# A change to a kernel

A Trainium2 kernel in Tile. Each change is traced through the code before it is run; then its result is given, and at the end why.

## The inputs

From the reference program:

~~~python
D_MODEL = 1024
BATCH = 1
SEQ = 256
DEPTH = 2
N_EVEN = (DEPTH + 1) // 2
N_ODD = DEPTH // 2
POOL_WINDOWS = (2, 4, 8, 16)
POOL_GROUPS = 4
POOL_WIDTH = D_MODEL // 2
POOL_GDIM = POOL_WIDTH // POOL_GROUPS
SGU_GROUPS = 4
SGU_WIDTH = D_MODEL // 2
SGU_GDIM = SGU_WIDTH // SGU_GROUPS
SGU_CHUNK = 128
EVEN_IN = POOL_WIDTH + 2 * SGU_WIDTH
EVEN_MIX = POOL_WIDTH + SGU_WIDTH
NSA_HEADS = 8
NSA_KV_GROUPS = 2
NSA_HPG = NSA_HEADS // NSA_KV_GROUPS
NSA_HEAD_DIM = 64
NSA_WIDTH = NSA_HEADS * NSA_HEAD_DIM
NSA_KV_WIDTH = NSA_KV_GROUPS * NSA_HEAD_DIM
CMP_BLOCK = 32
CMP_STRIDE = 16
CMP_HIDDEN = 128
SEL_BLOCK = 64
SEL_TOPK = 16
WINDOW = 512
Q_BLOCK = 128
FORCE_SCORE = 1.0e4
ROPE_THETA = 500000.0
ROPE_DIM = NSA_HEAD_DIM // 4
RET_HEADS = 4
RET_HEAD_DIM = 128
RET_WIDTH = RET_HEADS * RET_HEAD_DIM
RET_CHUNK = 128
RET_THETA = 10000.0
ODD_IN = NSA_WIDTH + 6 * NSA_KV_WIDTH + 3 * NSA_HEADS + 4 * RET_WIDTH
ODD_MIX = NSA_WIDTH + RET_WIDTH
NEG_INF = -1.0e30
N_MOD = 9
def setup_inputs(seed=0):
    out = dict(first_inputs(seed))
    for name, value in second_inputs(seed + 1).items():
        if name != "x":
            out[name + "_2"] = value
    return out
def setup_inputs(seed=0):
    import zlib
    import numpy as np
    out = dict(_drawn_inputs(seed))
    spreads = {}
    factors = {'ev_sgu_ln_g': 2.706,
     'ev_sgu_ln_b': 6.956,
     'od_cmp_k_pos': 8.0,
     'norm_g_2': 4.208,
     'da_subln_2': 8.0,
     'ga_q_norm_2': 8.0,
     'ga_k_norm_2': 8.0}
    for name, (base, spread) in spreads.items():
        noise = np.random.default_rng([zlib.crc32(name.encode()), seed]).standard_normal(out[name].shape)
        drawn = base * np.exp(spread * noise) if base else spread * noise
        out[name] = __import__('jax').numpy.asarray(drawn.astype(out[name].dtype))
    for name, factor in factors.items():
        out[name] = (out[name] * factor).astype(out[name].dtype)
    return out
~~~

## The kernel

This version passes the check below. Parts that the changes do not touch are left out, as marked.

~~~python
import math
from contextlib import contextmanager
import numpy as np
import concourse.bass as bass
import concourse.tile as tile
from concourse import mybir
F32 = mybir.dt.float32
F32R = mybir.dt.float32r
I32 = mybir.dt.int32
AF = mybir.ActivationFunctionType
ALU = mybir.AluOpType
AX = mybir.AxisListType
PSUM = bass.MemoryType.PSUM
P = 128
D = 1024
KD = D // P
T = 256
F = 2816
# ... lines 19 to 34 stand in the diff
        self.bufs = {**psum, **sbuf}
        with tc.tile_pool(name=name + "_p", bufs=1, space=PSUM, reuse_waits="tile") as pp, \
# ... lines 37 to 50 stand in the diff
            tag = self.bufs[tag]
        pool = self.pp if tag in self.psum else self.sb
# ... lines 53 to 69 stand in the diff
        mm(out, lh, rl, start=False, stop=False)
        mm(out, ll, rh, start=False, stop=last)
    def bcast(self, tag, name, row, n):
        t = self.t(tag, (P, n), name="bc")
        self.nc.sync.dma_start(t, self.a[name][row:row + 1, :n].to_broadcast([P, n]))
        return t
    def rstd(self, ss, n, scale, eps):
        nc = self.nc
        m = self.st(n)
        nc.vector.tensor_scalar(m, ss, scale, eps, op0=ALU.mult, op1=ALU.add)
# ... lines 80 to 103 stand in the diff
        res = []
        for _ in range(KD):
            if two:
                res.append((self.t("xt", dt=F32R, name="xh"), self.t("xt", dt=F32R, name="xl")))
# ... lines 108 to 124 stand in the diff
                    for tt in range(2):
                        nc.tensor.transpose(ps[:, k, tt * P:tt * P + P], sc[tt][:, (k0 + k) * P:(k0 + k + 1) * P], self.ident)
                for k in range(2):
                    kk = k0 + k
                    hi, lo = res[kk]
                    if two:
                        hi, lo = hi[:, si * T:si * T + T], lo[:, si * T:si * T + T]
                    if bcol is None:
                        nc.scalar.activation(hi, ps[:, k], AF.Copy, scale=acol(kk))
                        nc.vector.scalar_tensor_tensor(lo, ps[:, k], acol(kk), hi.bitcast(F32), op0=ALU.mult, op1=ALU.subtract)
                    else:
                        full = self.t("full", (P, T))
                        nc.scalar.activation(full, ps[:, k], AF.Identity, scale=acol(kk), bias=bcol(kk))
                        nc.vector.tensor_copy(hi, full)
                        nc.vector.tensor_tensor(lo, full, hi.bitcast(F32), op=ALU.subtract)
        return res
    def split_t(self, src, ntt, tag, out):
# ... lines 142 to 144 left out
        for k in range(KD):
# ... lines 146 to 149 left out
            hi, lo = t[:, :n], t[:, n:]
# ... lines 151 to 157 left out
        nc.scalar.activation(t, g, AF.Tanh, scale=0.5)
# ... lines 159 to 163 left out
    def parts(self, tag, h, n):
        nc = self.nc
        hh = self.t(tag, dt=F32R, name="hh")[:, :n]
        nc.scalar.copy(hh, h)
# ... lines 168 to 179 stand in the diff
        for f in range(NF):
            ps = self.t("gu", (P, 2, T))
            for j, src in enumerate((gate(f), up(f))):
                w = self.weight(src, 8)
                for k in range(KD):
                    self.mm3(ps[:, j], w[0][:, k], w[1][:, k], xt[k][0], xt[k][1], k == 0, k == KD - 1)
# ... lines 186 to 197 stand in the diff
            hh, hl = parts
            for tt in range(4):
                s = slice(tt * P, tt * P + P)
                self.mm3(acc[tt], hh[:, s], hl[:, s], w[0][:, f % 2], w[1][:, f % 2], f == 0, f == NF - 1)
        for f in range(NF):
            ps = [self.t("gu") for _ in range(2)]
            wt = [self.weight(src, 8) for src in (gate(f), up(f))]
            for h in ((slice(0, T), slice(T, 2 * T)) if f < 2 else (slice(0, 2 * T),)):
                for j in range(2):
                    for k in range(KD):
                        self.mm3(ps[j][:, h], wt[j][0][:, k], wt[j][1][:, k], xt[k][0][:, h], xt[k][1][:, h], k == 0, k == KD - 1)
            hid.append(self.hidden("hid", ps[0], ps[1], 512))
            parts = self.parts("tmp", hid[-1], 512)
            if acc is None:
                acc = [self.t("acc", name="y0") for _ in range(4)]
            if prev:
                lower(*prev)
# ... lines 215 to 220 stand in the diff
        held = []
        for f in range(NF):
            parts = self.parts("tmp" if f < tail else "hid", hid[f], 512)
            if f % 2 == 0:
                w = self.weight(down(1, f // 2), 2)
            if f < tail:
# ... lines 227 to 232 stand in the diff
            s = slice(tt * P, tt * P + P)
            for f, parts, w in held:
                self.mm3(acc1[tt], parts[0][:, s], parts[1][:, s], w[0][:, f % 2], w[1][:, f % 2], False, f == NF - 1)
        return [[acc[tt], acc1[tt]] for tt in range(4)]
    def project(self, xt, tts, w, n, ps, tail=0):
        for _ in self.project_steps(xt, tts, w, n, ps, tail):
            pass
    def project_steps(self, xt, tts, w, n, ps, tail=0):
        wts = []
# ... lines 242 to 247 left out
        for kp in range(q - tail):
# ... lines 249 to 253 left out
        for kp in range(q - tail, q):
# ... lines 255 to 261 left out
    def project_streams(self, xt, w, ps):
        wts = [None] * 4
        for s in range(2):
            banks = ps(s)
            for kp in range(KD // 2):
                if s == 0:
                    wts[kp] = self.weight(w(kp), 2)
                for kk in range(2):
                    k = 2 * kp + kk
                    for i in range(2):
                        c = slice((2 * s + i) * P, (2 * s + i) * P + P)
                        self.mm3(banks[i], xt[k][0][:, c], xt[k][1][:, c], wts[kp][0][:, kk], wts[kp][1][:, kk], k == 0, k == KD - 1)
            yield s, banks
# ... lines 275 to 279 left out
    def setup(self):
        nc, a, cp = self.nc, self.a, self.cp
        self.x = []
        for tt in range(4):
            self.x.append(cp.tile([P, D], F32, name=f"x{tt}"))
        for tt in range(2):
# ... lines 286 to 288 left out
        self.cols = cp.tile([P, NCOL], F32, name="cols")
# ... lines 290 to 292 left out
        self.mhalf = cp.tile([P, 8], F32, name="mhalf")
        nc.vector.memset(self.mhalf, -0.5)
    def col(self, base):
        return lambda k: self.cols[:, base + k:base + k + 1]
    def rope_tables(self):
        nc, a = self.nc, self.a
        pos_i = self.cp.tile([P, 2], I32, name="pos_i")
        nc.sync.dma_start(pos_i, a["positions"])
        pos = self.st(2)
        nc.vector.tensor_copy(pos, pos_i)
        inv = self.t("rope", (P, 72), name="inv")
        nc.sync.dma_start(inv, a["inv_freq"].to_broadcast([P, 72]))
        self.cos = self.cp.tile([P, 2, 72], F32, name="cos")
        self.sin = self.cp.tile([P, 2, 72], F32, name="sin")
        two_pi = 2 * math.pi
        c1 = 6.28125
        c2 = float(np.float32(math.floor((two_pi - c1) * 2 ** 22) / 2 ** 22))
        c3 = float(np.float32(two_pi - c1 - c2))
        magic = 1.5 * 2 ** 23
        pi = float(np.nextafter(np.float32(math.pi), np.float32(0)))
        ang = self.t("rope", (P, 2, 72), name="ang")
        for tt in range(2):
            nc.vector.tensor_scalar(ang[:, tt], inv, pos[:, tt:tt + 1], None, op0=ALU.mult)
        n = self.t("rope", (P, 2, 72), name="n")
        nc.vector.tensor_scalar(n, ang, 1.0 / two_pi, magic, op0=ALU.mult, op1=ALU.add)
        nc.vector.tensor_single_scalar(n, n, magic, op=ALU.subtract)
        for c in (c1, c2, c3):
            nc.vector.scalar_tensor_tensor(ang, n, -c, ang, op0=ALU.mult, op1=ALU.add)
        nc.vector.tensor_scalar(ang, ang, pi, -pi, op0=ALU.min, op1=ALU.max)
        nc.scalar.activation(self.sin, ang, AF.Sin)
        m = self.t("rope", (P, 2, 72), name="m")
        nc.vector.tensor_single_scalar(m, ang, -1.0, op=ALU.mult)
        nc.vector.tensor_tensor(ang, ang, m, op=ALU.max)
# ... lines 326 to 394 stand in the diff
                                        gc[:, 4 * h:4 * h + 4].unsqueeze(2).to_broadcast([P, 4, P]), op=ALU.mult)
                ps = self.t(tag, name="gps")
                nc.tensor.matmul(ps, self.ones, d.rearrange("p a b -> p (a b)"), start=True, stop=True)
                nc.scalar.copy(g[:, h * 512:h * 512 + 512], ps)
            out.append(g)
        return out
    def gelu2(self, out, x, n):
        nc = self.nc
        s = self.t("gl")[:, :n]
        nc.scalar.activation(s, x, AF.Square)
        nc.vector.tensor_scalar(s, s, 0.044715, 1.0, op0=ALU.mult, op1=ALU.add)
        nc.vector.tensor_mul(s, s, x)
        nc.scalar.activation(s, s, AF.Tanh, scale=math.sqrt(2 / math.pi))
# ... lines 408 to 414 stand in the diff
        self.project(xt, range(2), lambda kp: a["ev_w_in_x"][0, kp], 512, pa)
        lng, lnb = self.bcast("row", "sgu_ln", 0, 512), self.bcast("row", "sgu_ln", 1, 512)
        vn = []
        for tt in range(2):
            v = self.t("av", name="v")
# ... lines 420 to 440 left out
        sb = self.t("cst", (1, 512), name="sgu_b")
        nc.sync.dma_start(sb, a["sgu_b"])
        av = []
        for tt in range(2):
# ... lines 445 to 457 left out
        def pool_out(g, d):
# ... lines 459 to 461 left out
            sc = self.cols[:, C_PSCALE + g:C_PSCALE + g + 1]
# ... lines 463 to 465 left out
        yt = []
        for c in range(4):
# ... lines 468 to 477 left out
            last = d
        yt.append(pool_out(3, last))
        for g in range(4):
            gs = slice(g * P, g * P + P)
            ps = self.t("gu", name="mps")[:, :T]
            for tt in range(2):
                o = ps[:, tt * P:tt * P + P]
                nc.tensor.matmul(o, vn[tt][:, gs], ws[:, g], start=True, stop=False)
                nc.tensor.matmul(o, self.ones[:1], sb[:, gs], start=False, stop=True)
            y = self.t("df", (P, T), name="yb")
            nc.vector.scalar_tensor_tensor(y, ut[g], 0.5, ps, op0=ALU.mult, op1=ALU.mult)
            t = self.t("yt", dt=F32R, name="yhl")
# ... lines 490 to 495 stand in the diff
        nc = self.nc
        xv = x.rearrange("p (h w) -> p h w", w=width)
        x1, x2 = xv[:, :, :half], xv[:, :, half:2 * half]
        c = self.cos[:, tt, base:base + half].unsqueeze(1).to_broadcast([P, heads, half])
        s = self.sin[:, tt, base:base + half].unsqueeze(1).to_broadcast([P, heads, half])
        n = heads * half
        t = [self.t("rt", (P, T))[:, :n].rearrange("p (h w) -> p h w", w=half) for _ in range(3)]
        nc.vector.tensor_tensor(t[0], x1, s, op=ALU.mult)
        nc.gpsimd.tensor_tensor(t[1], x2, s, op=ALU.mult)
        nc.vector.tensor_tensor(t[2], x2, c, op=ALU.mult)
        nc.vector.tensor_tensor(x1, x1, c, op=ALU.mult)
        nc.vector.tensor_tensor(x1, x1, t[1], op=ALU.subtract)
# ... lines 508 to 514 stand in the diff
            yield from self.project_steps(xt, range(2), lambda kp: a["od_w_in"][i, kp], n, ps)
            z[name] = []
            for tt in range(2):
                t = self.t("L", name="z" + name)[:, :n]
                nc.scalar.activation(t, ps[tt][:, :n], AF.Copy, scale=scale)
                z[name].append(t)
# ... lines 521 to 539 left out
        for tt in range(2):
# ... lines 541 to 543 left out
        for tt in range(2):
            self.rope_half(z["q"][tt], 8, 64, 8, 64, tt)
        chunk(2, "wg", 280)
        for tt in range(2):
# ... lines 548 to 551 left out
        kt = [[self.t("L", (P, 2, T), name="kt") for _ in range(2)] for _ in range(2)]
# ... lines 553 to 557 left out
        qt = []
        def keys_t():
# ... lines 560 to 564 left out
            for i in range(2):
                t = self.t("L", (P, 2, T), name="qt")
                for j in range(2):
                    hp = 2 * i + j
# ... lines 569 to 572 left out
        def compress(i):
            c0 = i * P
            ps = pair_t(z["kv"], slice(c0, c0 + P))
            src = []
# ... lines 577 to 630 left out
        for _ in range(2):
# ... lines 632 to 640 left out
        def scores_cmp(t):
            ts = slice(t * P, t * P + P)
            gate = z["wg"][t][:, 256:280].rearrange("p (h c) -> p h c", c=3)
# ... lines 644 to 658 left out
            pc = self.t("A", (P, 8, 32), name="pc")
# ... lines 660 to 662 left out
        def values_cmp(t):
            pc = state["pc", t]
# ... lines 665 to 671 left out
        def scores(t, h):
            nk = t + 1
            ts = slice(t * P, t * P + P)
            gate = z["wg"][t][:, 256:280].rearrange("p (h c) -> p h c", c=3)
# ... lines 676 to 721 left out
        for _ in ret:
# ... lines 723 to 728 left out
        for h in range(4):
            hs = slice(h * P, h * P + P)
# ... lines 731 to 741 left out
        for tt in range(2):
            po = self.t("o", (P, 4, P), name="po")
            mv = self.st(8)
            for h in range(4):
                hs = slice(h * P, h * P + P)
# ... lines 747 to 760 left out
        yt = self.split_t(lambda tt, k: (yc, yd)[k // 4][tt][:, k % 4 * P:k % 4 * P + P], 2, "tp", "xt")
# ... lines 762 to 765 left out
        ps = self.t("S", name="sps")[:, :nk]
        nc.tensor.matmul(ps, q, k, start=True, stop=True)
        nm, s = self.st(1), self.st(1)
        nc.vector.tensor_reduce(nm, ps, axis=AX.X, op=ALU.max, negate=True)
        p = self.t("A", name="p")[:, :nk]
        nc.scalar.activation(p, ps, AF.Exp, bias=nm, accum_out=s)
        return p, s
    def values(self, o, p, v, kts):
# ... lines 774 to 778 left out
        pT = self.t("A", (P, 4, P), name="pT")
        nc.scalar.copy(pT[:, :n], tps[:, :n])
        for j, kt in enumerate(kts):
            nc.tensor.matmul(o, pT[:, j], v(kt), start=j == 0, stop=j == n - 1)
    def da_mixer(self):
# ... lines 784 to 789 stand in the diff
        ls = self.st(2)
        nc.vector.tensor_reduce(ls, lp, axis=AX.X, op=ALU.add)
        le = self.st(2)
        nc.scalar.activation(le, ls, AF.Exp)
        nlam = self.t("nlam", (P, 1))
        nc.vector.tensor_tensor(nlam, le[:, 1:2], le[:, 0:1], op=ALU.subtract)
        nc.vector.tensor_single_scalar(nlam, nlam, 0.2, op=ALU.subtract)
# ... lines 797 to 810 stand in the diff
            w = self.weight(a["da_w_qk"][which, h], 8)
            for k in range(KD):
                self.mm3(ps, w[0][:, k], w[1][:, k], xt[k][0], xt[k][1], k == 0, k == KD - 1)
            z = self.t("rz", (P, T), name="z")
            zs = self.t("rz", (P, T), name="zs")
            scale = 0.125 if which == 0 else 1.0
# ... lines 817 to 833 left out
        po, s0s, probs, ys, yt = {}, {}, {}, {}, []
        def keys(qt):
            return (0, 1, 2, 3) if qt < 2 else (2, 3)
        def att_scores(h, qt):
            kts = keys(qt)
            k0, nk = kts[0] * P, len(kts) * P
# ... lines 840 to 844 left out
            nc.vector.scalar_tensor_tensor(c1, c1, s0, nlam, op0=ALU.mult, op1=ALU.mult)
            nc.vector.tensor_copy(s0s[h][:, qt:qt + 1], s0)
            nc.vector.scalar_tensor_tensor(p0, p1, c1, p0, op0=ALU.mult, op1=ALU.add)
            probs[h, qt] = p0
        def att_values(h, qt):
            if qt == 0:
# ... lines 851 to 862 stand in the diff
            m = self.st(4)
            nc.vector.scalar_tensor_tensor(m, ss, 1.0 / P, e, op0=ALU.mult, op1=ALU.add)
            r = self.st(4)
            nc.gpsimd.tensor_tensor(r, m, self.mhalf[:, :4], op=ALU.pow)
            nc.gpsimd.tensor_tensor(o, o, r.unsqueeze(2).to_broadcast([P, 4, P]), op=ALU.mult)
            ys[h] = o
        def transpose(h):
            o = ys.pop(h)
            ps = self.t("tp", name="tps")
            for tt in range(4):
                nc.tensor.transpose(ps[:, tt * P:tt * P + P], o[:, tt], self.ident)
            hi, lo = self.t("yt", dt=F32R, name="yh"), self.t("yt", dt=F32R, name="yl")
            nc.scalar.activation(hi, ps, AF.Copy, scale=sub)
            nc.vector.scalar_tensor_tensor(lo, ps, sub, hi.bitcast(F32), op0=ALU.mult, op1=ALU.subtract)
            yt.append((hi, lo))
# ... lines 878 to 880 left out
        for n in range(len(seq) + 1):
            if n < len(seq):
                h, qt = seq[n]
                att_scores(h, qt)
                if h < 7 and qt in (0, 2):
                    project(h + 1, 1 if qt == 0 else 0)
            if n >= 1:
                h, qt = seq[n - 1]
                att_values(h, qt)
                if qt == 3:
# ... lines 891 to 899 stand in the diff
        nc = self.nc
        n = heads * w
        sv = src.rearrange("p (h w) -> p h w", w=w)
        t = self.t("z", name="rp")[:, :n]
        sw = src.rearrange("p (m two) -> p m two", two=2)
        tv = t.rearrange("p (m two) -> p m two", two=2)
        sb = cs[:, 1].rearrange("p (m two) -> p m two", two=2)
        hw = w // 2
        for i in range(2):
            nc.gpsimd.tensor_tensor(
                tv[:, :, i].rearrange("p (h m) -> p h m", m=hw), sw[:, :, 1 - i].rearrange("p (h m) -> p h m", m=hw),
                sb[:, :, i].unsqueeze(1).to_broadcast([P, heads, hw]), op=ALU.mult)
        nc.vector.tensor_tensor(out.rearrange("p (h w) -> p h w", w=w), sv, cs[:, 0].unsqueeze(1).to_broadcast([P, heads, w]), op=ALU.mult)
        nc.vector.tensor_tensor(out, out, t, op=ALU.add)
    def ga_mixer(self):
        nc, a = self.nc, self.a
        cs = self.t("cs", (P, 2, 2, P))
# ... lines 917 to 923 stand in the diff
            nc.scalar.copy(z, ps)
            zv = z.rearrange("p (h d) -> p h d", d=P)
            sq = self.t("z", name="sq")[:, :w]
            nc.gpsimd.tensor_tensor(sq, z, z, op=ALU.mult)
            ss = self.st(n)
            nc.vector.tensor_reduce(ss, sq.rearrange("p (h d) -> p h d", d=P), axis=AX.X, op=ALU.add)
# ... lines 930 to 939 left out
        v, kt, qT = [], [], []
        for s, ps in self.project_streams(xt, lambda kp: a["ga_w_in"][2, kp], lambda s: [self.t(("pr", "S")[s], name="kv") for _ in range(2)]):
# ... lines 942 to 945 left out
            src = [heads(ps[i][:, :T], 2, 2 * s + i, 1) for i in range(2)]
            if s == 0:
                kt = [self.t("kt") for _ in range(2)]
            for g in range(2):
                tp = self.t("tp", name="tps")[:, :T]
# ... lines 951 to 953 left out
        def query_steps(c):
            ps = [self.t("pr", name="q") for _ in range(2)]
            yield from self.project_steps(xt, range(2), lambda kp: a["ga_w_in"][c, kp], 512, ps)
            src = [heads(ps[tt], 4, tt, 0) for tt in range(2)]
            yield
            for h in range(4):
                tp = self.t("tp", name="tps")[:, :T]
# ... lines 961 to 966 left out
        for _ in query_steps(0):
# ... lines 968 to 970 left out
        po, sm, probs = {}, {}, {}
# ... lines 972 to 976 left out
        def att_values(hb, hh, qt):
            if hh == 0:
                po[hb, qt] = self.t("po", (P, 4, P))
            self.values(po[hb, qt][:, hh], probs.pop((hb, hh, qt)), lambda j: v[j][:, hb * P:hb * P + P], range(4))
            if hh == 3:
                nc.vector.tensor_tensor(y[qt][hb].rearrange("p (h d) -> p h d", d=P), po[hb, qt], sm[hb, qt].unsqueeze(2).to_broadcast([P, 4, P]), op=ALU.mult)
        seq = [(hb, hh, qt) for hb in range(2) for qt in range(2) for hh in range(4)]
        for n in range(len(seq) + 1):
            if n < len(seq):
# ... lines 986 to 997 stand in the diff
    def dump(self, name):
        if name == self.stop:
            out = self.a["x4"] if "x4" in self.a else self.a["out"]
            for tt in range(out.shape[0]):
                self.nc.sync.dma_start(out[tt], self.x[tt])
            return True
        return False
# ... lines 1005 to 1085 stand in the diff
    Program(tc, a, stop).run()
def _stationary(w):
    n = w.shape[1] // P
    return w.reshape(KD, P, n, P).transpose(2, 1, 0, 3).reshape(n, P, KD * P)
def _moving(w):
    n = w.shape[1] // 512
    return w.reshape(4, 2, P, n, 512).transpose(3, 0, 2, 1, 4).reshape(n, 4, P, 1024)
def _columns(w):
    return w.reshape(-1, P).T
def _arrays(inp):
    f = np.float32
    g = {k: np.asarray(v) for k, v in inp.items()}
    o = {}
    o["x"] = g["x"].reshape(2, P, D)
    o["ctx"] = g["ctx_2"].reshape(2, P, D)
    o["positions"] = g["positions"].reshape(2, P).T
# ... lines 1102 to 1110 stand in the diff
    o["f_in"] = np.stack([np.stack([_stationary(g["ffn_w_in_2"][l, i]) for i in range(2)]) for l in range(2)])
    w = g["ffn_w_out_2"].reshape(2, 2, NF // 2, 2, P, 2, 512)
    o["f_out"] = w.transpose(0, 1, 5, 2, 4, 3, 6).reshape(2, 2, 2, NF // 2, P, 1024)
    o["f_out1"] = g["ffn_w_out_2"][1, 1].reshape(NF, P, D)
# ... lines 1115 to 1124 left out
    for i, w in enumerate((2, 4, 8, 16)):
        lo = np.maximum(t + 1 - w, 0)
# ... lines 1127 to 1139 left out
    tt = np.arange(T).reshape(2, P).T[:, :, None]
# ... lines 1141 to 1152 left out
    qk = w[:, :2048].reshape(D, 16, P)[:, :, perm].reshape(D, 2048)
# ... lines 1154 to 1185 left out
~~~

## The check

Each version is built for the chip and then run in the instruction-level simulator with its race detector on. The run must end, and the outputs must be finite and agree with the reference within bounds. A version can fail by a data race, a semaphore race, a deadlock, NaN or inf, wrong values, a read of memory that it has not written, or a refusal by the build. The simulator fills memory that was never written with NaN and refuses most reads of bytes that still belong to an earlier tile. Tile gives a tile its slot at its first write; tiles of one tag take their slots in the order in which the code first writes them, while other ready work may be reordered; a deadlock over slots is found when the kernel is built. The race detector takes semaphore waits and drains, with what follows from them, as order. Queue order serves between TensorE's matmuls and transposes, except in the row-tile case below; on another engine it does not order a compute instruction's write after an earlier compute instruction's read, whatever the distance. It also counts as data races, when nothing orders them, two engines on one PSUM bank and 32-partition quadrant, reads included; two matmuls from different row tiles of one tiling mode into one bank and quadrant; and two Pool instructions in which different Q7 cores both read or both write the same 16 partitions, the cores being counted from each operand's start partition. A wait on an engine's compute instruction covers its earlier compute instructions. Most reads of SBUF or PSUM bytes last written under another tensor's name are refused, padding included.

## Change 1, to the kernel above

~~~diff
--- before.py
+++ after.py
@@ -19,16 +19,12 @@
 NF = F // P
 EPS = 1e-6
 BIG = 1.0e30
-RAW, RING = 4, 5
-ARAW, ARING = 2, 3
-LOW = 10_000_000
-BACK = 24
+RAW, RING, TAIL = 3, 5, 3
 NCOL = 32 + 4 + 144 + 96
 C_MIXPRE, C_FFNPRE, C_PSCALE, C_ADAB, C_NORMG = 0, 16, 32, 36, 180
 class Program:
     def __init__(self, tc, a, stop=None):
         self.tc, self.nc, self.a, self.stop = tc, tc.nc, a, stop
-        self.low = LOW
     @contextmanager
     def phase(self, name, psum, sbuf):
         tc = self.tc
@@ -37,14 +33,6 @@
                 tc.tile_pool(name=name + "_s", bufs=1, reuse_waits="tile") as sp:
             self.pp, self.sb, self.psum = pp, sp, psum
             yield
-    @contextmanager
-    def background(self):
-        tc = self.tc
-        kept = tc.cur_priority
-        tc.cur_priority = self.low
-        yield
-        self.low = tc.cur_priority
-        tc.cur_priority = kept
     def t(self, tag, shape=(P, 512), dt=F32, name=None):
         name = name or tag
         if isinstance(self.bufs[tag], str):
@@ -53,17 +41,15 @@
         return pool.tile(list(shape), dt, name=name, tag=tag, bufs=self.bufs[tag])
     def st(self, n=1):
         return self.stp.tile([P, 8], F32, name="st", tag="st", bufs=40)[:, :n]
-    def split(self, pool, src, a, pre, raws, ring):
-        nc = self.nc
-        raw = pool.tile([P, 1024], F32, name="raw", tag=pre + "raw", bufs=raws)
+    def weight(self, src, a):
+        nc, wp = self.nc, self.wp
+        raw = wp.tile([P, 1024], F32, name="raw", tag="raw", bufs=RAW)
         nc.sync.dma_start(raw, src)
-        hi = pool.tile([P, 1024], F32R, name="whi", tag=pre + "hi", bufs=ring)
-        lo = pool.tile([P, 1024], F32R, name="wlo", tag=pre + "lo", bufs=ring)
+        hi = wp.tile([P, 1024], F32R, name="whi", tag="hi", bufs=RING)
+        lo = wp.tile([P, 1024], F32R, name="wlo", tag="lo", bufs=RING)
         nc.scalar.copy(hi, raw)
         nc.vector.tensor_sub(lo, raw, hi.bitcast(F32))
         return (hi.rearrange("p (a b) -> p a b", a=a), lo.rearrange("p (a b) -> p a b", a=a))
-    def weight(self, src, a):
-        return self.split(self.wp, src, a, "", RAW, RING)
     def mm3(self, out, lh, ll, rh, rl, first, last):
         mm = self.nc.tensor.matmul
         mm(out, lh, rh, start=first, stop=False)
@@ -80,24 +66,48 @@
         r = self.st(n)
         nc.gpsimd.tensor_tensor(r, m, self.mhalf[:, :n], op=ALU.pow)
         return r
-    def residual(self, y, x, g, eps, weight=1.0):
-        nc = self.nc
+    def square_sum(self, x, weight=1.0):
         ss = self.st(2)
         for n in range(2):
             junk = self.t("bt", name="junk")
-            nc.scalar.activation(junk, y[n], AF.Square, accum_out=ss[:, n:n + 1])
-        s = self.st(1)
-        nc.vector.tensor_tensor(s, ss[:, 0:1], ss[:, 1:2], op=ALU.add)
-        r = self.rstd(s, 1, 1.0 / D, eps)
-        if weight != 1.0:
-            r2 = self.st(1)
-            nc.vector.tensor_single_scalar(r2, r, weight, op=ALU.mult)
-            r = r2
+            self.nc.scalar.activation(junk, x[n], AF.Square, scale=D ** -0.5 / weight, accum_out=ss[:, n:n + 1])
+        return ss
+    def power(self, ss, eps):
+        nc = self.nc
+        m, r = self.st(1), self.st(1)
+        nc.vector.tensor_scalar(m, ss[:, 0:1], ss[:, 1:2], eps, op0=ALU.add, op1=ALU.add)
+        nc.gpsimd.tensor_tensor(r, m, self.mhalf[:, :1], op=ALU.pow)
+        return r
+    def residual(self, y, tt, g, eps, weight=1.0):
+        nc = self.nc
+        x = self.x[tt]
+        ss = self.square_sum(y, weight)
+        yg = []
+        for n in range(2):
+            t = self.t("bt", name="yg")
+            nc.vector.tensor_tensor(t, y[n], g[:, n * 512:n * 512 + 512], op=ALU.mult)
+            yg.append(t)
+        r = self.power(ss, eps / weight ** 2)
         for n in range(2):
             h = slice(n * 512, n * 512 + 512)
-            t = self.t("bt", name="yn")
-            nc.vector.scalar_tensor_tensor(t, y[n], r, g[:, h], op0=ALU.mult, op1=ALU.mult)
-            nc.vector.tensor_tensor(x[:, h], x[:, h], t, op=ALU.add)
+            nc.vector.scalar_tensor_tensor(x[:, h], yg[n], r, x[:, h], op0=ALU.mult, op1=ALU.add)
+    def rms(self, tt):
+        nc = self.nc
+        x = self.x[tt]
+        halves = [x[:, n * 512:n * 512 + 512] for n in range(2)]
+        r = self.power(self.square_sum(halves), EPS)
+        t = self.cp.tile([P, D], F32, name="xs", tag="xs", bufs=3)
+        for n in range(2):
+            nc.vector.tensor_scalar(t[:, n * 512:n * 512 + 512], halves[n], r, None, op0=ALU.mult)
+        self.xs[tt] = t
+    def update(self, y, g, eps, weight=1.0, last=False):
+        for tt in range(len(y)):
+            self.residual(y[tt], tt, g[tt // 2], eps, weight)
+            if last:
+                self.nc.sync.dma_start(self.a["out"][tt], self.x[tt])
+            elif tt == 1:
+                for i in range(2):
+                    self.rms(i)
     def norm_t(self, streams, tag):
         nc = self.nc
         two = len(streams) == 2
@@ -108,17 +118,12 @@
             else:
                 t = self.t("xt", dt=F32R, name="xhl")
                 res.append((t[:, :T], t[:, T:]))
-        for si, (xs, acol, bcol) in enumerate(streams):
+        for si, (acol, bcol) in enumerate(streams):
             sc = []
-            for x in xs:
-                t = self.t("xs", (P, D))
-                ss = self.st(1)
-                nc.scalar.activation(t, x, AF.Square, accum_out=ss)
-                r = self.rstd(ss, 1, 1.0 / D, EPS)
-                for h in range(2):
-                    hs = slice(h * 512, h * 512 + 512)
-                    nc.vector.tensor_scalar(t[:, hs], x[:, hs], r, None, op0=ALU.mult)
-                sc.append(t)
+            for tt in (2 * si, 2 * si + 1):
+                if tt not in self.xs:
+                    self.rms(tt)
+                sc.append(self.xs.pop(tt))
             for k0 in range(0, KD, 2):
                 ps = self.t(tag, (P, 2, T), name="tps")
                 for k in range(2):
@@ -168,12 +173,12 @@
         hl = self.t(tag, dt=F32R, name="hl")[:, :n]
         nc.vector.tensor_sub(hl, h, hh.bitcast(F32))
         return hh, hl
-    def ffn256(self, xt, gate, up, down):
+    def ffn256(self, xt, gate, up, down, ada=0):
         acc = None
-        prev = None
-        def lower(f, parts, w):
+        held = []
+        def lower(f, parts, w, tts):
             hh, hl = parts
-            for tt in range(2):
+            for tt in tts:
                 for n in range(2):
                     s = slice(tt * P, tt * P + P)
                     self.mm3(acc[tt][n], hh[:, s], hl[:, s], w[0][:, n], w[1][:, n], f == 0, f == NF - 1)
@@ -186,12 +191,15 @@
             parts = self.parts("hp", self.hidden("tmp", ps[:, 0], ps[:, 1], T), T)
             if acc is None:
                 acc = [[self.t("acc", name="y") for _ in range(2)] for _ in range(2)]
-            if prev:
-                lower(*prev)
-            prev = (f, parts, self.weight(down(f), 2))
-        lower(*prev)
+            if f in range(1, NF - TAIL + 1):
+                lower(*held.pop(0), range(2))
+            held.append((f, parts, self.weight(down(f), 2)))
+            self.ada(ada * (f + 1) // NF - ada * f // NF)
+        for tt in range(2):
+            for h in held:
+                lower(*h, (tt,))
         return acc
-    def ffn512(self, xt, gate, up, down):
+    def ffn512(self, xt, gate, up, down, ada=0):
         acc = None
         hid, prev, w = [], None, None
         def lower(f, parts, w):
@@ -215,6 +223,7 @@
             if f % 2 == 0:
                 w = self.weight(down(0, f // 2), 2)
             prev = (f, parts, w)
+            self.ada(ada // 2 * (f + 1) // NF - ada // 2 * f // NF)
         lower(*prev)
         acc1 = [self.t("gu", name="y1") for _ in range(4)]
         tail = NF - 8
@@ -227,6 +236,7 @@
                 for tt in range(4):
                     s = slice(tt * P, tt * P + P)
                     self.mm3(acc1[tt], parts[0][:, s], parts[1][:, s], w[0][:, f % 2], w[1][:, f % 2], f == 0, False)
+                self.ada(ada // 2 * (f + 1) // tail - ada // 2 * f // tail)
             else:
                 held.append((f, parts, w))
         for tt in range(4):
@@ -326,69 +336,45 @@
         nc.vector.tensor_scalar(ang, ang, -1.0, math.pi / 2, op0=ALU.mult, op1=ALU.add)
         nc.scalar.activation(self.cos, ang, AF.Sin)
     def ada_setup(self):
-        nc, a, cp = self.nc, self.a, self.cp
-        c = cp.tile([P, 2, KD], F32, name="c")
-        nc.sync.dma_start(c, a["cond"])
-        self.sel = cp.tile([4, 2], F32, name="sel")
-        nc.sync.dma_start(self.sel, a["sel"])
-        t = cp.tile([P, 2, KD], F32, name="ct")
-        nc.scalar.activation(t, c, AF.Tanh, scale=0.5)
-        nc.vector.scalar_tensor_tensor(t, t, 1.0, c, op0=ALU.add, op1=ALU.mult)
-        nc.vector.tensor_single_scalar(t, t, 0.5, op=ALU.mult)
-        self.cond = cp.tile([P, KD, 4], F32R, name="cond")
+        nc, cp = self.nc, self.cp
+        self.cond = cp.tile([P, 2, D], F32, name="cond")
+        nc.sync.dma_start(self.cond, self.a["cond"].to_broadcast([P, 2 * D]).rearrange("p (s d) -> p s d", s=2))
         for s in range(2):
-            nc.scalar.copy(self.cond[:, :, s], t[:, s])
-            nc.vector.tensor_sub(self.cond[:, :, 2 + s], t[:, s], self.cond[:, :, s].bitcast(F32))
+            t = cp.tile([P, D], F32, name="ct", tag="xs", bufs=3)
+            nc.scalar.activation(t, self.cond[:, s], AF.Tanh, scale=0.5)
+            nc.vector.scalar_tensor_tensor(self.cond[:, s], t, 1.0, self.cond[:, s], op0=ALU.add, op1=ALU.mult)
         self.mcol = cp.tile([P, 2, 9, 2, KD], F32, name="mcol")
         self.ada_done = 0
-    def ada_chunk(self, weight, bank, m4):
-        nc, a = self.nc, self.a
-        if self.ada_done == 36:
-            return
-        l, n = divmod(self.ada_done, 18)
-        self.ada_done += 1
-        v, half = n // 2, n % 2
-        ps = bank()
-        for kp in range(KD // 2):
-            w = weight(a["ada_w"][l, n, kp], 2)
-            for kk in range(2):
-                k = 2 * kp + kk
-                nc.tensor.matmul(ps[:4], self.cond[:, k], w[0][:, kk], start=k == 0, stop=False)
-                nc.tensor.matmul(ps[:4], self.cond[:, k], w[1][:, kk], start=False, stop=k == KD - 1)
-        m = m4()
-        nc.scalar.copy(m, ps[:4])
-        pc = bank()[:, :8].rearrange("p (s c) -> p s c", s=2)
-        for c in range(4):
-            nc.tensor.matmul(pc[:, :, c], m[:, c * P:c * P + P], self.sel, start=True, stop=True)
-        k0 = half * 4
-        out = self.mcol[:, l, v, :, k0:k0 + 4]
-        b = C_ADAB + (l * 9 + v) * 8 + k0
-        for s in range(2):
-            nc.vector.tensor_tensor(out[:, s], pc[:, s], self.cols[:, b:b + 4], op=ALU.add)
-            if v % 3 == 1:
-                g = C_NORMG + (l * 6 + 2 * (v // 3)) * 8 + k0
-                nc.vector.scalar_tensor_tensor(out[:, s], out[:, s], 1.0, self.cols[:, g:g + 4], op0=ALU.add, op1=ALU.mult)
-    def ada_back(self, n):
-        with self.background():
-            for _ in range(n):
-                self.ada_chunk(lambda src, a: self.split(self.ap, src, a, "a", ARAW, ARING),
-                               lambda: self.app.tile([P, 512], F32, name="adaps", tag="ada", bufs=1),
-                               lambda: self.ap.tile([4, 512], F32, name="m4", tag="m4", bufs=1))
-    def fill(self, n, tag):
+    def ada(self, n):
+        nc = self.nc
         for _ in range(n):
-            self.ada_chunk(self.weight, lambda: self.t(tag, name="adaps"), lambda: self.t("m4", (4, 512)))
+            l, r = divmod(self.ada_done, 9 * KD)
+            v, k = divmod(r, KD)
+            self.ada_done += 1
+            w = self.t("aw", (P, D))
+            nc.sync.dma_start(w, self.a["ada_w"][l, r])
+            for s in range(2):
+                junk = self.t("aj", (P, D))
+                nc.vector.tensor_tensor_reduce(junk, w, self.cond[:, s], 0.5, 0.0, op0=ALU.mult, op1=ALU.add, accum_out=self.mcol[:, l, v, s, k:k + 1])
+            if k == KD - 1:
+                m = self.mcol[:, l, v]
+                b = C_ADAB + (l * 9 + v) * KD
+                nc.vector.tensor_tensor(m, m, self.cols[:, b:b + KD].unsqueeze(1).to_broadcast([P, 2, KD]), op=ALU.add)
+                if v % 3 == 1:
+                    g = C_NORMG + (l * 6 + 2 * (v // 3)) * KD
+                    nc.vector.scalar_tensor_tensor(m, m, 1.0, self.cols[:, g:g + KD].unsqueeze(1).to_broadcast([P, 2, KD]), op0=ALU.add, op1=ALU.mult)
     def modulation(self, l, k, s):
-        assert self.ada_done >= (l * 9 + k + 2) * 2
+        assert self.ada_done >= (l * 9 + k + 2) * KD
         return (lambda kk: self.mcol[:, l, k + 1, s, kk:kk + 1], lambda kk: self.mcol[:, l, k, s, kk:kk + 1])
     def gates(self, l, k, streams, tag):
         nc = self.nc
-        assert self.ada_done >= (l * 9 + k + 3) * 2
+        assert self.ada_done >= (l * 9 + k + 3) * KD
         b = C_NORMG + (l * 6 + 2 * (k // 3) + 1) * 8
         out = []
         for s in range(streams):
             gc = self.st(KD)
             nc.vector.tensor_tensor(gc, self.mcol[:, l, k + 2, s], self.cols[:, b:b + KD], op=ALU.mult)
-            g = self.t("gate", (P, D))
+            g = self.cp.tile([P, D], F32, name="gate", tag="xs", bufs=3)
             for h in range(2):
                 d = self.t("diag", (P, 4, P))
                 nc.vector.tensor_tensor(d, self.ident.unsqueeze(1).to_broadcast([P, 4, P]),
@@ -408,7 +394,8 @@
         nc.vector.scalar_tensor_tensor(out, s, 1.0, x, op0=ALU.add, op1=ALU.mult)
     def even_mixer(self):
         nc, a = self.nc, self.a
-        xt = self.norm_t([(self.x[:2], self.col(C_MIXPRE), None)], "gu")
+        xt = self.norm_t([(self.col(C_MIXPRE), None)], "gu")
+        self.rope_tables()
         pv = [self.t("acc", name="pv") for _ in range(2)]
         self.project(xt, range(2), lambda kp: a["ev_w_in_x"][1, kp], 512, pv)
         pa = [self.t("acc", name="pa") for _ in range(2)]
@@ -490,6 +477,9 @@
             nc.scalar.copy(t[:, :T], y)
             nc.vector.tensor_sub(t[:, T:], y, t[:, :T].bitcast(F32))
             yt.append((t[:, :T], t[:, T:]))
+        self.ada_setup()
+        for tt in range(2):
+            nc.sync.dma_start(self.x[2 + tt], a["ctx"][tt])
         banks = [[self.t("acc", name="yo") for _ in range(2)] for _ in range(2)]
         return self.out_proj(yt, lambda n, kp: a["ev_w_out"][n, kp], banks)
     def rope_half(self, x, heads, width, half, base, tt):
@@ -508,7 +498,7 @@
         nc.vector.tensor_tensor(x2, t[2], t[0], op=ALU.add)
     def odd_mixer(self):
         nc, a = self.nc, self.a
-        xt = self.norm_t([(self.x[:2], self.col(C_MIXPRE + 8), None)], "tp")
+        xt = self.norm_t([(self.col(C_MIXPRE + 8), None)], "tp")
         z = {}
         def chunk_steps(i, name, n, scale=1.0):
             ps = [self.t("pr", name="zps") for _ in range(2)]
@@ -784,6 +774,14 @@
         nc, a = self.nc, self.a
         cs = self.t("cs", (P, 2, T))
         nc.sync.dma_start(cs, a["da_rope"])
+        xt = self.norm_t([self.modulation(0, 3, s) for s in range(2)], "tp")
+        v = [[None, None] for _ in range(4)]
+        for c in range(2):
+            for s, ps in self.project_streams(xt, lambda kp: a["da_w_v"][c, kp], lambda s: [self.t(("pr", "S")[s], name="vps") for _ in range(2)]):
+                for i in range(2):
+                    t = self.t("v")
+                    nc.scalar.copy(t, ps[i])
+                    v[2 * s + i][c] = t
         lam = self.bcast("lam", "lam", 0, 256).rearrange("p (i j d) -> p i j d", i=2, j=2)
         lp = self.t("lam", (P, 2, 64), name="lp")
         nc.vector.tensor_tensor(lp, lam[:, :, 0], lam[:, :, 1], op=ALU.mult)
@@ -797,14 +795,6 @@
         sub = self.t("sub", (P, 1))
         nc.sync.dma_start(sub, a["subln"])
         nc.vector.tensor_single_scalar(sub, sub, 0.8, op=ALU.mult)
-        xt = self.norm_t([(self.x[2 * s:2 * s + 2],) + self.modulation(0, 3, s) for s in range(2)], "tp")
-        v = [[None, None] for _ in range(4)]
-        for c in range(2):
-            for s, ps in self.project_streams(xt, lambda kp: a["da_w_v"][c, kp], lambda s: [self.t(("pr", "S")[s], name="vps") for _ in range(2)]):
-                for i in range(2):
-                    t = self.t("v")
-                    nc.scalar.copy(t, ps[i])
-                    v[2 * s + i][c] = t
         qs, ks = {}, {}
         def project(h, which):
             ps = self.t("pr", name="qps")
@@ -851,12 +841,12 @@
                 po[h] = self.t("po", (P, 4, P))
             self.values(po[h][:, qt], probs.pop((h, qt)), lambda kt: v[kt][h // 4][:, h % 4 * P:h % 4 * P + P], keys(qt))
         def finish(h):
-            o = self.t("o", (P, 4, P))
+            o = self.cp.tile([P, 4, P], F32, name="o", tag="xs", bufs=3)
             nc.scalar.copy(o, po.pop(h))
             e = self.st(4)
             nc.vector.tensor_tensor(e, s0s[h], s0s[h], op=ALU.mult)
             nc.vector.tensor_single_scalar(e, e, EPS, op=ALU.mult)
-            sq = self.t("o", (P, 4, P), name="sq")
+            sq = self.cp.tile([P, 4, P], F32, name="sq", tag="xs", bufs=3)
             nc.gpsimd.tensor_tensor(sq, o, o, op=ALU.mult)
             ss = self.st(4)
             nc.vector.tensor_reduce(ss, sq, axis=AX.X, op=ALU.add)
@@ -891,9 +881,8 @@
                     finish(h)
                 if qt == 1 and h:
                     transpose(h - 1)
+        transpose(7)
         g = self.gates(0, 3, 2, "pr")
-        self.fill(4, "pr")
-        transpose(7)
         banks = [[self.t(n, name="yo") for n in tags] for tags in (("S", "S", "S", "po"), ("tp", "tp", "pr", "pr"))]
         return self.out_proj(yt, lambda n, kp: a["da_w_out"][n, kp], banks), g
     def rope_pairs(self, out, src, cs, heads, w):
@@ -917,7 +906,7 @@
         nc.sync.dma_start(cs, a["ga_rope"])
         qn = self.t("qn", (P, 2, P))
         nc.sync.dma_start(qn, a["qk_norm"].to_broadcast([P, 2 * P]).rearrange("p (a b) -> p a b", a=2))
-        xt = self.norm_t([(self.x[2 * s:2 * s + 2],) + self.modulation(1, 3, s) for s in range(2)], "tp")
+        xt = self.norm_t([self.modulation(1, 3, s) for s in range(2)], "tp")
         def heads(ps, n, tt, which):
             w = n * P
             z = self.t("z")[:, :w]
@@ -986,12 +975,9 @@
                 att_scores(*seq[n])
             if n < 6:
                 next(more, None)
-            if n == 10:
-                self.fill(3, "pr")
             if n >= 1:
                 att_values(*seq[n - 1])
         g = self.gates(1, 3, 1, "pr")
-        self.fill(3, "pr")
         yt = self.split_t(lambda tt, k: y[tt][k // 4][:, k % 4 * P:k % 4 * P + P], 2, "tp", "yt")
         banks = [[self.t(n, name="yo") for _ in range(2)] for n in ("S", "pr")]
         return self.out_proj(yt, lambda n, kp: a["ga_w_out"][n, kp], banks), g
@@ -1005,81 +991,63 @@
     def run(self):
         tc = self.tc
         with tc.tile_pool(name="const", bufs=1) as self.cp, tc.tile_pool(name="wts", bufs=1) as self.wp, tc.tile_pool(name="stat", bufs=1) as self.stp:
-            with tc.tile_pool(name="ada", bufs=1) as self.ap, tc.tile_pool(name="adap", bufs=1, space=PSUM) as self.app:
-                if self.first():
-                    return
-            self.second()
+            if not self.first():
+                self.second()
     def first(self):
         nc, a = self.nc, self.a
+        self.xs = {}
         self.setup()
-        self.bufs, self.psum = {"rope": 4}, {}
         for l in range(2):
             if l == 0:
-                ph = self.phase("even", {"gu": 3, "acc": 4}, {"rope": 4, "xs": 2, "xt": 8, "yt": 8, "cst": 7, "row": 2, "av": 4, "u": 4, "df": 3, "gl": 3, "bt": 4})
+                ph = self.phase("even", {"gu": 3, "acc": 4}, {"rope": 4, "xt": 8, "yt": 8, "cst": 7, "row": 2, "av": 4, "u": 4, "df": 3, "gl": 3, "bt": 4, "g": 1})
             else:
-                ph = self.phase("odd", {"tp": 2, "S": 2, "o": 1, "pr": 2}, {"xs": 2, "xt": 8, "L": 19, "A": 6, "rt": 4, "qk": 4, "gl": 1, "row": 1, "bt": 2,
+                ph = self.phase("odd", {"tp": 2, "S": 2, "o": 1, "pr": 2}, {"xt": 8, "L": 19, "A": 6, "rt": 4, "qk": 4, "gl": 1, "row": 1, "bt": 4, "g": 1,
                                 "msk": 2, "cmsk": 2, "flag": 1, "kct": 1, "pct": 2})
             with ph:
-                if l == 0:
-                    y = self.even_start()
-                else:
-                    y = self.odd_mixer()
-                g = self.bcast("xs", "mix_post", l, D)
-                for tt in range(2):
-                    self.residual(y[tt], self.x[tt], g, EPS)
+                y = self.odd_mixer() if l else self.even_mixer()
+                g = self.bcast("g", "mix_post", l, D)
+                self.update(y, [g], EPS)
                 if self.dump(f"mix{l}"):
                     return True
-            with self.phase(f"ffn{l}", {"gu": 3, "acc": 4}, {"xs": 2, "xt": 8, "tmp": 6, "hp": 6, "bt": 4, "g": 1}):
-                xt = self.norm_t([(self.x[:2], self.col(C_FFNPRE + 8 * l), None)], "gu")
-                y = self.ffn256(xt, lambda f: a["w_gate"][l, f], lambda f: a["w_up"][l, f], lambda f: a["w_down"][l, f])
+            with self.phase(f"ffn{l}", {"gu": 3, "acc": 4}, {"xt": 8, "tmp": 6, "hp": 10, "bt": 4, "g": 1, "aw": 2, "aj": 1}):
+                xt = self.norm_t([(self.col(C_FFNPRE + 8 * l), None)], "gu")
+                y = self.ffn256(xt, lambda f: a["w_gate"][l, f], lambda f: a["w_up"][l, f], lambda f: a["w_down"][l, f], 12)
                 g = self.bcast("g", "ffn_post", l, D)
-                for tt in range(2):
-                    self.residual(y[tt], self.x[tt], g, 4 * EPS)
+                self.update(y, [g], 4 * EPS)
                 if self.dump(f"ffn{l}"):
                     return True
         return False
-    def even_start(self):
-        self.rope_tables()
-        self.ada_setup()
-        self.ada_back(BACK)
-        for tt in range(2):
-            self.nc.sync.dma_start(self.x[2 + tt], self.a["ctx"][tt])
-        return self.even_mixer()
     def second(self):
         nc, a = self.nc, self.a
         for l in range(2):
             for i in range(2):
                 k = 6 * i
                 n = 1 if l == 1 and i == 1 else 2
-                with self.phase(f"b{l}f{i}", {"gu": 4, "acc": 4}, {"xs": 2, "full": 3, "xt": 16 // (3 - n), "diag": 2, "gate": n, "bt": 4, "m4": 1,
-                                **({"hid": 22, "tmp": 10} if n == 2 else {"tmp": 6, "hp": 6})}):
-                    self.fill(2 * (l * 9 + k + 3) - self.ada_done, "gu")
-                    xt = self.norm_t([(self.x[2 * s:2 * s + 2],) + self.modulation(l, k, s) for s in range(n)], "gu")
-                    g = self.gates(l, k, n, "gu")
+                if n == 2:
+                    sb = {"hid": 22, "tmp": 10, "diag": "tmp", "bt": "tmp", "aw": 2, "aj": 1}
+                else:
+                    sb = {"tmp": 6, "hp": 10, "diag": "tmp", "bt": 4}
+                with self.phase(f"b{l}f{i}", {"gu": 4, "acc": 4}, {"full": 3, "xt": 8 * n, **sb}):
+                    xt = self.norm_t([self.modulation(l, k, s) for s in range(n)], "gu")
                     up = (lambda f: a["f_in"][l, i, f], lambda f: a["f_in"][l, i, NF + f])
                     if n == 2:
-                        y = self.ffn512(xt, *up, lambda h, f: a["f_out"][l, i, h, f])
+                        y = self.ffn512(xt, *up, lambda h, f: a["f_out"][l, i, h, f], 24 if l else 48)
                     else:
                         y = self.ffn256(xt, *up, lambda f: a["f_out1"][f])
-                    for tt in range(2 * n):
-                        self.residual(y[tt], self.x[tt], g[tt // 2], 4 * EPS, 0.5)
-                        if n == 1:
-                            nc.sync.dma_start(a["out"][tt], self.x[tt])
+                    g = self.gates(l, k, n, "gu")
+                    self.update(y, g, 4 * EPS, 0.5, n == 1)
                     if self.dump(f"b{l}ffn{i}"):
                         return
                 if i == 0:
-                    n = 2 - l
                     if l == 0:
-                        ph = self.phase("da", {"tp": 2, "S": 3, "pr": 2, "po": 1}, {"xs": 2, "full": 2, "xt": 16, "yt": 16, "v": 8, "q": 2, "k": 4, "rz": 4, "A": 7, "o": 3,
-                                        "cs": 1, "lam": "rz", "nlam": 1, "sub": 1, "gate": "xs", "diag": "A", "bt": "o", "m4": "A"})
+                        ph = self.phase("da", {"tp": 2, "S": 3, "pr": 2, "po": 1}, {"full": 2, "xt": 16, "yt": 16, "v": 8, "q": 2, "k": 4, "rz": 4, "A": 7,
+                                        "cs": 1, "lam": "rz", "nlam": 1, "sub": 1, "diag": "A", "bt": "A"})
                     else:
-                        ph = self.phase("ga", {"tp": 2, "S": 3, "pr": 2, "po": 1}, {"xs": 2, "full": 3, "xt": 16, "yt": 8, "v": 4, "kt": 2, "qt": 8, "y": 4, "A": 7, "z": 8,
-                                        "cs": 1, "qn": 1, "gate": "xs", "diag": 1, "bt": 3, "m4": "A"})
+                        ph = self.phase("ga", {"tp": 2, "S": 3, "pr": 2, "po": 1}, {"full": 3, "xt": 16, "yt": 8, "v": 4, "kt": 2, "qt": 8, "y": 4, "A": 7, "z": 8,
+                                        "cs": 1, "qn": 1, "diag": "A", "bt": "z"})
                     with ph:
-                        self.fill(2 * (l * 9 + 6) - self.ada_done, "tp")
                         y, g = (self.da_mixer, self.ga_mixer)[l]()
-                        for tt in range(2 * n):
-                            self.residual(y[tt], self.x[tt], g[tt // 2], EPS)
+                        self.update(y, g, EPS)
                         if self.dump(f"b{l}mix"):
                             return
 def build(tc, a, stop=None):
@@ -1102,9 +1070,8 @@
     o["ident"] = np.eye(P, dtype=f)
     o["cols"] = np.concatenate([_columns(g[n]) for n in ("ln_mix_pre", "ln_ffn_pre", "ev_pool_scale", "ada_b_2", "norm_g_2")], 1)
     o["mix_post"], o["ffn_post"] = g["ln_mix_post"], g["ln_ffn_post"]
-    o["cond"] = np.stack([g["c_2"].reshape(KD, P).T, g["c_ctx_2"].reshape(KD, P).T], 1)
-    o["sel"] = np.concatenate([np.eye(2, dtype=f)] * 2, 0)
-    o["ada_w"] = np.stack([_moving(g["ada_w_2"][l]) for l in range(2)])
+    o["cond"] = np.concatenate([g["c_2"].reshape(1, D), g["c_ctx_2"].reshape(1, D)], 1)
+    o["ada_w"] = g["ada_w_2"].transpose(0, 2, 1).reshape(2, 9 * KD, P, D)
     o["w_gate"] = np.stack([_stationary(g["ffn_w_gate"][l]) for l in range(2)])
     o["w_up"] = np.stack([_stationary(g["ffn_w_up"][l]) for l in range(2)])
     o["w_down"] = g["ffn_w_down"].reshape(2, NF, P, D)
~~~

### Trace

**Step 1. Hunks in order.**
- Constants: RAW 4→3, TAIL=3 is new; ARAW, ARING, LOW, BACK, `self.low` and `background` go.
- `split` folds into `weight` (pool `wp`, tags raw 3, hi 5, lo 5).
- `residual` splits into `square_sum`, `power`, `residual`; `rms` and `update` are new (`cp` tag "xs", bufs 3).
- `norm_t` takes its scaled rows from `self.xs`.
- `ffn256` holds up to three lower products; `ffn256` and `ffn512` call `self.ada`.
- `ada_setup`, `ada` now use Vector reductions ("aw", "aj") and no PSUM; `gates` puts its result in `cp` "xs".
- Mixers: `rope_tables`, `ada_setup` and the context loads move; in `da_mixer` `norm_t` and V move up, and `o`, `sq` go to "xs"; `fill` disappears.
- `run`, `first`, `second`: PSUM pool "adap" goes; `gates` in the FFN phases moves from before the FFN to after it; tag tables change.
- `_arrays`: `cond` and `ada_w` get new layouts, `sel` goes.

**Step 2. Weights.** The old `split` with prefix "" and the new `weight` write the same three tiles. A raw tile of `weight` is read by one `nc.scalar.copy` and one `tensor_sub`, then is free, so for the weights three slots cost only overlap.

**Step 3. Does the new residual give the same value?** The scale is `D ** -0.5 / weight`, so each half sums y²/(D·w²). `power` adds both halves and `eps / weight ** 2`, then raises to -0.5. That is w/√(mean y² + eps), the former r·weight. With w = 0.5 and eps 4e-6 the added term is 16e-6, and 0.25·16e-6 = 4e-6. The algebra agrees. `tensor_scalar` takes `ss[:, 1:2]` as a [P,1] pointer scalar beside an immediate; the Trainium skill's VectorE page allows a scalar operand of either form.

**Step 4. `ffn256` holding.** f=0: nothing pops, one is appended. f=1..19 (`range(1, 20)`): pop one, append one. f=20 and 21 append only, so held has products 19, 20, 21. At f=21 the hi ring holds down(19), down(20), gate, up; down(21) takes the fifth slot. "hp" holds 6 of 10. Each accumulator meets f=0 first with start and f=21 last. No cycle here.

**Step 5. `ada` counts.** `ffn256` gives 12 in each of the two first phases: 24. b0f0 needs 16 for modulation and 24 for gates. `ffn512` gives 24 over 22 trips; the second loop calls `self.ada` in its first tail = 22 − 8 = 14 trips and telescopes to another 24, so 72 after b0f0. Demands: b0f1 72, b1f0 96, ga 120, b1f1 144. Every assert holds. The reduction yields 0.5·Σ w·c·(1+tanh(c/2)), which is Σ w·silu(c); `transpose(0, 2, 1)` puts the output column on the partition, in agreement with `mcol[..., k]`.

**Step 6. SBUF "xs", three slots.** In an n=2 FFN: gates take slots 0 and 1, `rms(0)` takes slot 2, `rms(1)` waits for g[0], whose last readers are the two residuals already written before it. In the next `norm_t`, `rms(2)` takes g[1]'s slot and `rms(3)` one released by stream 0's transposes, which are written earlier. In da, `finish(h)` takes `o` and `sq`, and `transpose(h - 1)` reads the old `o` before `finish(h)` is written; three suffice. This tag closes.

**Step 7. PSUM in the moved `gates`.** Does the tag passed to `gates` still have a free slot at its new place? The phase is `{"gu": 4, "acc": 4}`: eight one-bank slots. `ffn512` allocates `acc = [self.t("acc", name="y0") for _ in range(4)]` and then `acc1 = [self.t("gu", name="y1") for _ in range(4)]`. The second loop writes all four y1 tiles for f=0, so all four "gu" slots become y1. It returns `[[acc[tt], acc1[tt]] for tt in range(4)]`: both halves leave live, unevacuated.

Next come these lines:
`y = self.ffn512(xt, *up, ..., 24 if l else 48)`
`g = self.gates(l, k, n, "gu")`
`self.update(y, g, 4 * EPS, 0.5, n == 1)`

The first trip in `gates`, s=0, h=0: `ps = self.t(tag, name="gps")` with tag "gu", then `nc.tensor.matmul(ps, self.ones, ...)`. This is the fifth live "gu" tile, and its first write needs a y1 to be released.

**Step 8. Can any y1 be released first?** y1[0] is y[0][1]. Its readers are the Square in `square_sum` and `nc.vector.tensor_tensor(t, y[n], g[:, n * 512:n * 512 + 512], op=ALU.mult)` with n=1. That multiply reads g[0][:, 512:1024], written by `nc.scalar.copy(g[:, h * 512:h * 512 + 512], ps)` in the h=1 trip, from a gps tile. So gps waits for y1[0]'s release, the release waits for the multiply, and the multiply waits for gps. y1[1] needs g[0] equally; y1[2] and y1[3] need g[1], which also comes from "gu". Could reordering free one? No: the edges are data dependencies and slots, and every one of the four slots is caught. `acc` slots cannot serve, since the tag is "gu". In the earlier version `gates` stood ahead of the FFN, when "gu" was not held. The cycle is closed at b0f0.

**Step 9. The other callers.** With n=1, `ffn256` keeps its result in "acc" and "gu" is free, so b1f1 does not jam. In da and ga, `gates` uses "pr" before the output banks are taken. The cycle belongs to b0f0, b0f1 and b1f0.

**Step 10. Does space refuse it earlier?** b0f0 in bytes per partition: hid 45056, tmp 20480, aw 8192, aj 4096, full 3072, xt 32768 make 113664; wts 53248; stat 1280; const about 41336 (x 16384, xs 12288, cond 8192, the rest small). The sum is about 209528 against about 212,800, so it fits. The da and ga totals cannot be formed, because shapes for q, k and qt are left out.

**Step 11. Weighing.** Arithmetic, counts and the "xs" ring hold. The moved `gates` call asks for a fifth "gu" bank while four unread results occupy the tag and need that very gate to be read. This holds on every schedule, and slot cycles are found at build. The forecast is a deadlock in phase b0f0; an unseen space refusal in da or ga is the only lesser rival.

Verdict before the run: it deadlocks (chance of passing: 3 in 100).

### Result

The version deadlocked.

~~~text
DeadlockException: Deadlock detected!
Tile gps_9715 (needed by I-9716, InstMatmult from kernel.py::383) is waiting for a slot of tag 'gu' of pool 'b0f0_p' (bufs=4); all of that tag's slots are held by y1_9140, y1_9141, y1_9142, y1_9143.
Tile whi_10128 (needed by I-10130, InstTensorCopy from kernel.py::50) is waiting for a slot of tag 'hi' of pool 'wts' (bufs=5); all of that tag's slots are held by whi_10014, whi_10032, whi_10110, whi_9978, whi_9996.
Tile raw_10253 (needed by I-10254, InstDMACopy from kernel.py::47) is waiting for a slot of tag 'raw' (without tag= or offset=, a tile's tag is its name) of pool 'wts' (bufs=3); all of that tag's slots are held by raw_10126, raw_10144, raw_10162.
If the tiles on a line above must be live at the same time, raise bufs= for their tag or give some of them another tag.
  line 1149, in kernel: with tile.TileContext(nc) as tc:
~~~

## Trying a fix

Steps 7 and 8 found it: gps_9715 at line 383 is the fifth "gu" tile of b0f0_p, and y1_9140 to y1_9143 hold all four slots. Gates must precede `acc1`, yet follow `norm_t`, whose kept rows share "xs".

~~~diff
--- before.py
+++ after.py
@@ -1030,4 +1030,5 @@
                 with self.phase(f"b{l}f{i}", {"gu": 4, "acc": 4}, {"full": 3, "xt": 8 * n, **sb}):
                     xt = self.norm_t([self.modulation(l, k, s) for s in range(n)], "gu")
+                    g = self.gates(l, k, n, "gu")
                     up = (lambda f: a["f_in"][l, i, f], lambda f: a["f_in"][l, i, NF + f])
                     if n == 2:
@@ -1035,5 +1036,4 @@
                     else:
                         y = self.ffn256(xt, *up, lambda f: a["f_out1"][f])
-                    g = self.gates(l, k, n, "gu")
                     self.update(y, g, 4 * EPS, 0.5, n == 1)
                     if self.dump(f"b{l}ffn{i}"):
~~~

Each gps is copied out before the FFN fills "gu". The gate asserts need 24, 72, 96 and 144 columns, against 24, 72, 120 and 144 done. Two gates stay in "xs" through an n=2 FFN, leaving one slot for `rms(0)`; `rms(1)` follows g[0]'s last reader. Pool sizes stay unchanged. The remaining risk is a later fault in da, ga or the new Vector reductions, which the deadlock hid. Chance of passing: 80 in 100.

The patched version passed the check.

The run confirms that the earlier `gates` line cures the slot cycle; the patched version was not run on a chip. It gives up the late gates: in an n=2 phase two "xs" slots stay taken through the FFN. "must precede `acc1`" holds for n=2 only, and as long as `gates` keeps the tag "gu" and the y1 tiles are not copied out; with n=1 the move was not needed. That it must "follow `norm_t`" was not tested by a run. By the slots of "gu", another place is inside `ffn512`, after `lower(*prev)` and before `acc1`; that was not run either.

## Why change 1 failed

The deciding rule comes from the message and Tile's slots: when all slots of its tag are held, a tile's first write waits until one is released, and no reordering helps when every such release needs the waiting tile or one that is first written after it in the tag. Here the multiplies that read the y1 tiles need the second halves of the gates, whose gps tiles come after gps_9715. The waits of `whi_10128` and `raw_10253` belong to tiles with later numbers, and the patched version passes with the same `RAW` and `RING`, so they followed from the first wait. Before the change, `gates` stood ahead of the FFN, so `nc.scalar.copy` had evacuated its PSUM tiles before `ffn512` took the whole tag for `acc1`.

On a chip. The build stops while the instructions are being ordered, so no program exists and nothing reaches a chip.

The trace in hindsight. The forecast was right, and steps 7 and 8 decided it.

Step 6 rests partly on left-out lines, since "`transpose(h - 1)` reads the old `o`" depends on the order in `seq`, which is not printed. The const figure "about 41336" in step 10 also counts tiles set up in left-out lines. The patched version differs only in the place of `gates`, so its pass settles, for that version and under the check, the open doubts about space, the three-slot "xs" ring, the `ada` counts, and da and ga.

To carry over. When a call that takes a tile, in PSUM or in SBUF, is moved past a block that leaves tiles of the same tag live, count the free slots of that tag at the new place. If none is free, check whether some holder can be released without the moved call's own result; if none can, the build finds a deadlock.
